# A change to a kernel

A Trainium2 kernel in raw Bass. Each change is traced through the code before it is run; then its result is given, and at the end why.

## The inputs

From the reference program:

~~~python
D_MODEL = 1024
BATCH = 1
SEQ = 256
DEPTH = 2
GRID_W = 64
CTX_LEN = 256
N_HEADS = 8
QK_NOPE = 64
QK_ROPE = 32
V_DIM = 64
Q_RANK = 384
KV_RANK = 256
QK_DIM = QK_NOPE + QK_ROPE
ROPE_BASE = 10000.0
Q_BLOCK = 128
CONV_WIDTH = 512
CONV_K = 3
FOURIER_GROUPS = 4
FOURIER_GROUP_CH = 128
FOURIER_WIDTH = FOURIER_GROUPS * FOURIER_GROUP_CH
N_EXPERTS = 32
TOP_K = 4
F_EXPERT = 256
F_SHARED = 256
ROUTED_SCALE = 2.5
N_BRANCHES = 3
EPS = 1e-6
KV_END = KV_RANK + QK_ROPE
Q_END = KV_END + Q_RANK
CB_END = Q_END + CONV_WIDTH
CC_END = CB_END + CONV_WIDTH
CX_END = CC_END + CONV_WIDTH
FOUR_END = CX_END + FOURIER_WIDTH
PROJ_WIDTH = FOUR_END + N_BRANCHES * D_MODEL
kernel_name = "hybrid_mla_conv_fourier_moe_dit"
_drawn_inputs = setup_inputs
def setup_inputs(seed: int = 0) -> dict:
    key = jax.random.key(seed)
    ks = jax.random.split(key, 29)
    f32 = jnp.float32
    def nrm(k, shape, scale):
        return jax.random.normal(k, shape, f32) * scale
    D, L = D_MODEL, DEPTH
    return {
        "x": nrm(ks[0], (BATCH, SEQ, D), 1.0),
        "c": nrm(ks[1], (BATCH, D), 1.0),
        "ctx": nrm(ks[2], (BATCH, CTX_LEN, D), 1.0),
        "c_ctx": nrm(ks[3], (D,), 1.0),
        "w_ada": nrm(ks[4], (L, D, 6 * D), 0.5 * D ** -0.5),
        "b_ada": nrm(ks[5], (L, 6 * D), 0.02),
        "g_pre_mix": 1.0 + nrm(ks[6], (L, D), 0.02),
        "g_post_mix": 1.0 + nrm(ks[7], (L, D), 0.02),
        "g_pre_ffn": 1.0 + nrm(ks[8], (L, D), 0.02),
        "g_post_ffn": 1.0 + nrm(ks[9], (L, D), 0.02),
        "w_in": nrm(ks[10], (L, D, PROJ_WIDTH), D ** -0.5),
        "b_gate": nrm(ks[11], (L, N_BRANCHES * D), 0.02),
        "g_q": 1.0 + nrm(ks[12], (L, Q_RANK), 0.02),
        "w_uq": nrm(ks[13], (L, Q_RANK, N_HEADS * QK_DIM), Q_RANK ** -0.5),
        "g_kv": 1.0 + nrm(ks[14], (L, KV_RANK), 0.02),
        "w_ukv": nrm(ks[15], (L, KV_RANK, N_HEADS * (QK_NOPE + V_DIM)), KV_RANK ** -0.5),
        "w_mla_out": nrm(ks[16], (L, N_HEADS * V_DIM, D), (N_HEADS * V_DIM) ** -0.5),
        "conv_w": nrm(ks[17], (L, CONV_K, CONV_WIDTH), CONV_K ** -0.5),
        "w_conv_out": nrm(ks[18], (L, CONV_WIDTH, D), CONV_WIDTH ** -0.5),
        "w_four_out": nrm(ks[19], (L, FOURIER_WIDTH, D), FOURIER_WIDTH ** -0.5),
        "w_out": nrm(ks[20], (L, D, D), D ** -0.5),
        "w_router": nrm(ks[21], (L, D, N_EXPERTS), D ** -0.5),
        "b_router": nrm(ks[22], (L, N_EXPERTS), 0.01),
        "w_gate_e": nrm(ks[23], (L, N_EXPERTS, D, F_EXPERT), D ** -0.5),
        "w_up_e": nrm(ks[24], (L, N_EXPERTS, D, F_EXPERT), D ** -0.5),
        "w_down_e": nrm(ks[25], (L, N_EXPERTS, F_EXPERT, D), F_EXPERT ** -0.5),
        "w_gate_s": nrm(ks[26], (L, D, F_SHARED), D ** -0.5),
        "w_up_s": nrm(ks[27], (L, D, F_SHARED), D ** -0.5),
        "w_down_s": nrm(ks[28], (L, F_SHARED, D), F_SHARED ** -0.5),
    }
def setup_inputs(seed=0):
    import zlib
    import numpy as np
    out = dict(_drawn_inputs(seed))
    spreads = {}
    factors = {'g_post_ffn': 4.169, 'b_gate': 3.202, 'g_q': 8.0, 'g_kv': 8.0}
    for name, (base, spread) in spreads.items():
        noise = np.random.default_rng([zlib.crc32(name.encode()), seed]).standard_normal(out[name].shape)
        drawn = base * np.exp(spread * noise) if base else spread * noise
        out[name] = __import__('jax').numpy.asarray(drawn.astype(out[name].dtype))
    for name, factor in factors.items():
        out[name] = (out[name] * factor).astype(out[name].dtype)
    return out
~~~

## The kernel

This version passes the check below. Parts that the changes do not touch are left out, as marked.

~~~python
import numpy as np
import concourse.bass as bass
from concourse import mybir
from concourse.alu_op_type import AluOpType as ALU
from contextlib import ExitStack
DM, DEPTH, GRID_W = 1024, 2, 64
H, NOPE, ROPE, VD = 8, 64, 32, 64
QK = NOPE + ROPE
QR, KVR = 384, 256
CONV = 512
FG, FC = 4, 128
NE, TOPK, FE = 32, 4, 256
ROUTED_SCALE, EPS = 2.5, 1e-6
ROPE_BASE = 10000.0
P = 128
KC = DM // P
NTILE = 4
# ... lines 18 to 22 left out
BANKS = 8
ATT_SCALE = QK ** -0.5
ACTIVE = [NTILE, 2]
CAP = [P, P // 2]
# ... lines 27 to 29 left out
UNROLL = 4
BLOCKS = NE // UNROLL
# ... lines 32 to 50 left out
def attention_steps(l):
    units = attention_units(l)
    last = ACTIVE[l] // 2 - 1
# ... lines 54 to 155 left out
def hybrid_layers(nc, I, C, out):
# ... lines 157 to 160 left out
    def sb(name, shape, dt=f32):
        return ctx.enter_context(nc.sbuf_tensor(name, shape, dt))
    def sb_over(name, shape, first, views):
        with ExitStack() as lent:
            if first:
                lent.enter_context(nc.sbuf_tensor(name + "_skip", [P, first], f32))
            under = [lent.enter_context(nc.sbuf_tensor(n, size, f32r)) for n, size in views]
        return (sb(name, shape), *under)
    def one(name):
        return ctx.enter_context(nc.semaphore(name))
    def by_layer(name):
        return [one(f"{name}_{l}") for l in range(DEPTH)]
    with ctx:
        xres = sb("xres", [P, NTILE, DM])
        hT, h_lo = sb_over("hT", [P, KC, NTILE * P], 0, [("h_lo", [P, KC, NTILE * P])])
        ring, ring_lo = sb_over("ring", [P, SLOTS, 4096], 0, [("ring_lo", [P, SLOTS, 4096])])
        bT, bT_lo = sb_over("bT", [P, 4, 512], 0, [("bT_lo", [P, 4, 512])])
        cT, br_hi = sb_over("cT", [P, 4, 512], 0, [("br_hi", [P, 4, 512])])
        fT, fT_lo = sb_over("fT", [P, 4, 512], 0, [("fT_lo", [P, 4, 512])])
        tmp2 = sb("tmp2", [P, 2, 512])
        qkv, m_lo, qk_lo = sb_over("qkv", [P, 8192], 0, [("m_lo", [P, KC, 512]), ("qk_lo", [P, 4096])])
# ... lines 182 to 264 left out
        cols = lambda a, b: route[:, a:b].rearrange("p (t e) -> p t e", e=NE)
# ... lines 266 to 270 left out
        row_of_item = m_lo[:, 4:8, :].rearrange("p a b -> p (a b)").rearrange("p (n c) -> p n c", c=P)
        id_of_item = oT_lo[:, :, :].rearrange("p a b -> p (a b)").rearrange("p (n c) -> p n c", c=P)
        absent = qkv[:, 512:512 + P]
        oh_tmp = tmp2[:, 0, :].rearrange("p (t k e) -> p t k e", t=NTILE, k=TOPK)
        turn = qkv[:, 640:640 + MAX_ITEMS]
        score_T = tmp2[0:NE, 1, :]
        silu_s = act_s = tmp2
        dn_s = hT[:, 0:4, :].rearrange("p a b -> p (a b)").rearrange("p (k n) -> p k n", k=2)
        diag = [[head[:, 512 * i + P * k:512 * i + P * k + P] for k in range(TOPK)] for i in range(2)]
        late_junk = oT_b[:, 0:DM]
        acc = qkv[:, 0:4096].rearrange("p (t d) -> p t d", t=NTILE)
        hrow = [(probs_b if t < 2 else probsT_b)[:, DM * (t % 2):DM * (t % 2) + DM] for t in range(NTILE)]
        tab = wr[:, :, :].rearrange("p k e -> p (k e)").bitcast(u32)
        row_y = tab[:, 0:P + 1]
        row_g = [head[:, 1536:1537 + P].bitcast(u32), oT_b[:, 512:513 + P].bitcast(u32)]
        item_col, item_expert = tab[0:1, 136:136 + MAX_ITEMS], tab[0:1, 184:184 + MAX_ITEMS]
        wide = [DM, DM // 2]
        xg = [(probs_b if u < 2 else probsT_b)[:, DM * (u % 2):DM * (u % 2) + DM] for u in range(4)]
        xT = [oT_b[:, DM * j:DM * j + DM] for j in range(2)]
        x_hi = [oT_lo[:, 2 * j:2 * j + 2, :].rearrange("p a b -> p (a b)") for j in range(2)]
        x_lo = [h_lo[:, 4 + 2 * j:6 + 2 * j, :].rearrange("p a b -> p (a b)") for j in range(2)]
        pair = lambda w, j: w[:, :, 2 * j:2 * j + 2, :]
        e_hi = m_lo[:, :, :].rearrange("p k (a n) -> p a k n", a=2)
# ... lines 294 to 299 stand in the diff
        dn = [w.rearrange("p (k n) -> p k n", k=2) for w in
              (cT[:, :, :].rearrange("p a b -> p (a b)"), fT[:, :, :].rearrange("p a b -> p (a b)"),
               qkv[:, 4096:6144], qkv[:, 6144:8192])]
        picked = [[part_.rearrange("p (k d) -> p k d", k=2) for part_ in halves] for halves in
# ... lines 304 to 310 left out
        ada_d = [nc.dram_tensor(f"ada_{l}", (2, 6 * DM), f32, kind="Internal").ap() for l in range(DEPTH)]
        grow_d = [nc.dram_tensor(f"grow_{l}", (4, DM), f32, kind="Internal").ap() for l in range(DEPTH)]
        h_rows = scratch("h_rows", lambda l: (P * ACTIVE[l], DM), f32)
        y_rows = scratch("y_rows", lambda l: (P * ACTIVE[l] * TOPK, DM), f32)
        ps = ctx.enter_context(nc.psum_tensor("ps", [P, BANKS * 512], f32))
        psum_full = one("psum_full")
        emptied = {"act": one("emptied_by_act"), "dve": one("emptied_by_dve")}
        x_loaded = [one("x_loaded"), one("ctx_loaded")]
        consts_loaded, out_stored = one("consts_loaded"), one("out_stored")
        slot_loaded = {i: one(f"slot_loaded_{i}") for i in ("0", "0b", "1", "1b", "2", "2b", "3", "3b", "r2")}
        by_buffer = lambda name: [[one(f"{name}_{l}_{u}") for u in range(UNROLL)] for l in range(DEPTH)]
        gu_loaded, dn_loaded = by_buffer("gu_loaded"), by_buffer("dn_loaded")
        x_gathered, y_stored = by_buffer("x_gathered"), by_buffer("y_stored")
        params_loaded = by_layer("params_loaded")
        dft_loaded = one("dft_loaded")
        cond_loaded = one("cond_loaded")
# ... lines 327 to 337 left out
        conv_ready = by_layer("conv_ready")
        kpe_ready = one("kpe_ready")
        qrope_ready = one("qrope_ready")
        max_ready = by_layer("max_ready")
        prob_ready = by_layer("prob_ready")
        h_hi_ready, h_lo_ready = by_layer("h_hi_ready"), by_layer("h_lo_ready")
        w_hi_ready, w_lo_ready = by_layer("w_hi_ready"), by_layer("w_lo_ready")
        br_hi_ready, br_lo_ready = by_layer("br_hi_ready"), by_layer("br_lo_ready")
        v_hi_ready, v_lo_ready = by_layer("v_hi_ready"), by_layer("v_lo_ready")
        merged = by_layer("merged")
        x_updated = by_layer("x_updated")
        mask_ready = one("mask_ready")
        tri_loaded = one("tri_loaded")
        id_ready = one("id_ready")
        needed_ready = one("needed_ready")
        turn_ready = one("turn_ready")
        rows_ready = one("rows_ready")
        now_ready = by_layer("now_ready")
        h_stored = one("h_stored")
        sdn_loaded = one("sdn_loaded")
        acc_full, diag_ready = one("acc_full"), one("diag_ready")
        xt_full = by_layer("xt_full")
        gu_full = by_layer("gu_full")
        gu_part, e_hi_ready, e_lo_ready = one("gu_part"), one("e_hi_ready"), one("e_lo_ready")
        at_full = by_layer("at_full")
        y_full = by_layer("y_full")
        xt_act, xt_dve = by_layer("xt_act"), by_layer("xt_dve")
# ... lines 365 to 371 stand in the diff
        def wait_full(eng, *key):
            eng.wait_ge(psum_full, G.at[key] + 1)
        def wait_emptied(eng, *key):
            owner, n = G.emptied_at[G.at[key]]
            eng.wait_ge(emptied[owner], n)
        def bank(*key):
            b = G.at[key] % BANKS
            return ps[:, 512 * b:512 * b + 512]
        stream = []
        item_at, last_reader, loads, before = {}, [], [], []
# ... lines 382 to 397 left out
        area_lo = {"0": ring_lo[:, 0, :], "1": ring_lo[:, 1, :], "2": qk_lo[:, :], "3": ring_lo[:, 3, :]}
        first_item = []
# ... lines 400 to 405 left out
        for l in range(DEPTH):
            at = lambda w, k0, k1: w.rearrange("(k p) n -> p k n", p=P)[:, :, k0:k1]
            at_h = lambda w, k0, k1: w.rearrange("(p k) n -> p k n", k=KC)[:, :, k0:k1]
            last = ACTIVE[l] - 1
# ... lines 410 to 527 left out
        def _(sp):
            rows_of = lambda a: a.rearrange("(t p) d -> p t d", p=P)
            more = None
            def load_item(n):
                key, _, _, src, at_slot = stream[n]
                for kind, who in before[n]:
                    if kind == "psum":
                        wait_full(sp, *who)
                    elif kind == "piece":
                        wait_summed(sp, who)
                    else:
                        sp.wait_ge(gu_full[0], more * UNROLL + (NE - UNROLL + 1 + who))
                sp.dma_start(slot(*key), src).then_inc(slot_loaded[at_slot], 16)
            for l in range(DEPTH):
                act = ACTIVE[l]
                for n in range(first_item[l] + (3 if l else 0), first_item[l + 1]):
                    load_item(n)
                    m = n - first_item[l]
                    if l == 0 and m < 2:
                        sp.dma_start(xres[:, 2 * m:2 * m + 2, :], rows_of((I["x"][0], I["ctx"][0])[m])).then_inc(x_loaded[m], 16)
                def load_gate_up(u, b, e, first=False):
                    if not first:
                        sp.wait_ge(gu_full[l], 4 * b + u - 3)
                    elif u == 0:
                        wait_full(sp, l, "y", 2, KC - 1)
                    elif u < 3:
                        wait_full(sp, l, "out", act - 1, 1)
                    else:
                        wait_full(sp, l, "sgu", 1, 1)
                    src = lambda w: w[l][bass.ds(e, 1)].rearrange("a (p k) n -> p (a k n)", k=KC)
                    flat = lambda a: gu[u][:, a, :, :].rearrange("p k n -> p (k n)")
                    sp.dma_start(flat(0), src(I["w_gate_e"])).then_inc(gu_loaded[l][u], 16)
                    sp.dma_start(flat(1), src(I["w_up_e"])).then_inc(gu_loaded[l][u], 16)
                def load_down(u, b, e, first=False):
                    if not first:
                        sp.wait_ge(y_full[l], 4 * b + u - 3)
                    elif u < 2:
                        wait_full(sp, l, "y", 2, KC - 1)
                    else:
                        wait_full(sp, l, "h", 2, KC - 1)
                    sp.dma_start(dn[u], I["w_down_e"][l][bass.ds(e, 1)].rearrange("a (k p) n -> p (a k) n", p=P))\
                        .then_inc(dn_loaded[l][u], 16)
# ... lines 570 to 572 left out
                wait_full(sp, l, "out", act - 1, 1)
                sp.dma_start(tri, C["tri"]).then_inc(tri_loaded, 16)
                by_p = lambda w: w.rearrange("(p k) n -> p (k n)", k=KC)
                w = ring[:, SLOTS - 1, :].rearrange("p (a n) -> p a n", a=2)
                sp.dma_start(w[:, 0, :], by_p(I["w_gate_s"][l])).then_inc(shared_loaded, 16)
                sp.dma_start(w[:, 1, :], by_p(I["w_up_s"][l])).then_inc(shared_loaded, 16)
# ... lines 579 to 583 left out
                wait_emptied(sp, l, "items")
                more = sp.value_load(more_u[0:1, 0:1], min_val=0, max_val=4)
                with nc.sync.Fori(1, more + BLOCKS) as b:
                    for u in range(UNROLL):
                        e = sp.value_load(item_expert[:, bass.ds(4 * b + u, 1)], min_val=0, max_val=NE - 1)
                        load_gate_up(u, b, e)
                        load_down(u, b, e)
                sp.dma_start(dn_s, I["w_down_s"][l].rearrange("(k p) n -> p k n", p=P)).then_inc(sdn_loaded, 16)
                if l == 0:
                    for n in range(first_item[1], first_item[1] + 3):
                        load_item(n)
                for u in range(UNROLL):
                    sp.wait_ge(y_stored[l][u], more * 16 + 16 * BLOCKS)
                for t in range(act):
                    for i in range(2):
                        sp.dma_start(picked[t][i], y_rows[l].rearrange("(t p k) d -> t p k d", p=P, k=TOPK)[t][:, 2 * i:2 * i + 2, :])\
                            .then_inc(picked_loaded[t][i], 16)
            for t in range(2):
                sp.wait_ge(x_updated[DEPTH - 1], ACTIVE[DEPTH - 1] + t + 1)
                sp.dma_start(rows_of(out[0])[:, t, :], xres[:, t, :]).then_inc(out_stored, 16)
            sp.wait_ge(out_stored, 32)
        @block.gpsimd
        def _(pool):
# ... lines 607 to 624 left out
            for l in range(DEPTH):
# ... lines 626 to 640 left out
                def load_cols(lc):
                    for n in range(2):
                        pool.wait_ge(row_stored[n], 8 * (len(EARLY) + lc * len(ORDER)))
                    for s in range(2):
                        n_v = 6 if s == 0 or lc == 0 else 2
                        pool.dma_start(raw_col[lc][:, s, 2 - 2 * lc:n_v, :],
                                       ada_d[lc][s, DM * (2 - 2 * lc):DM * n_v].rearrange("(v p k) -> p v k", p=P, k=KC)).then_inc(cols_loaded, 16)
# ... lines 648 to 655 left out
                else:
                    pool.wait_ge(grow_stored, 48)
                    for n in range(2):
                        pool.dma_start(Grow[:, n, 0, :], grow_d[1][n:n + 1, :].to_broadcast([P, DM])).then_inc(grow_loaded, 16)
# ... lines 660 to 679 left out
                more = pool.value_load(more_u[0:1, 0:1], min_val=0, max_val=4)
                split = P // CAP[l]
# ... lines 682 to 696 left out
                    copied((16 * b + 4 * u - 7) if not first else 2 * u + 1)
                    pool.indirect_dma_start(out=xg[u][:, 0:wide[l]], out_offset=None, in_=source,
                                            in_offset=bass.IndirectOffsetOnAxis(ap=now_g[:, u:u + 1], axis=0),
                                            bounds_check=n_g, oob_is_err=False).then_inc(x_gathered[l][u], 16)
# ... lines 701 to 708 stand in the diff
                                            in_=y_e[u % 2][:, 0:wide[l]], in_offset=None,
                                            bounds_check=n_y, oob_is_err=False).then_inc(y_stored[l][u], 16)
                for u in range(UNROLL):
                    gather(u, 0, first=True)
                with nc.gpsimd.Fori(1, more + BLOCKS) as b:
                    for u in range(UNROLL):
                        gather(u, b)
                        store(u, b - 1, 16 * b + 4 * u - 5)
                for u in range(UNROLL):
                    store(u, more + (BLOCKS - 1), more * (4 * UNROLL) + (4 * NE - 7 + 2 * u))
        @block.scalar
        def _(act_e):
# ... lines 721 to 726 left out
            def square_at(l, src, into, width, over):
                act_e.wait_ge(ssq_ready[l], all_squares[l])
                all_squares[l] += 1
                nc.scalar.activation(over[:, 0:width], src, ACT.Square, accum_out=ssq[:, into:into + 1])\
# ... lines 731 to 735 left out
            for l in range(DEPTH):
                act = ACTIVE[l]
                n_tok = P * act
                def take_sums(*key):
                    for lc, c in chunks_after(l, *key):
# ... lines 741 to 745 left out
                        nc.scalar.activation(row, bank("sum", lc, c)[0:S, :], ACT.Copy).then_inc(emptied["act"], 1)
# ... lines 747 to 775 left out
                for k in range(KC):
                    nc.scalar.activation(h_hi[:, k, 0:n_tok], hT[:, k, 0:n_tok], ACT.Copy).then_inc(h_hi_ready[l], 1)
                def split_in(i):
                    if i < len(IN_TILES):
                        if i >= 2:
                            wait_full(act_e, l, *IN_TILES[i - 2])
                        nc.scalar.activation(in_hi(i), in_columns(act_e, l, i), ACT.Copy).then_inc(w_hi_ready[l], 1)
                for t in range(NTILE):
                    wait_full(act_e, l, "kv", t)
                    square(bank(l, "kv", t)[:, 0:KVR], 4 + t, KVR)
                    nc.scalar.activation(kvlat[:, t, :], bank(l, "kv", t)[:, 0:KV_END], ACT.Copy).then_inc(emptied["act"], 1)
                for t in range(act):
# ... lines 788 to 791 left out
                    nc.scalar.activation(qlat[:, t, :], bank(l, "q", t)[:, 0:QR], ACT.Copy).then_inc(emptied["act"], 1)
# ... lines 793 to 808 left out
                for t in range(NTILE):
                    for j in range(2):
# ... lines 811 to 813 left out
                        nc.scalar.activation(vtok[:, t, 4 * j:4 * j + 4, :], src[:, :, NOPE:], ACT.Copy).then_inc(emptied["act"], 1)
                        take_sums("kvup", t, j)
                n = 0
                for f in range(FG):
                    for s in range(act // 2):
                        wait_full(act_e, l, "four1", f, s)
                        nc.scalar.activation(four_ab[n], bank(l, "four1", f, s), ACT.Copy).then_inc(emptied["act"], 1)
# ... lines 821 to 823 left out
                for kind, u in attention_steps(l):
                    h, s = units[u]
                    if kind == "T":
                        wait_full(act_e, l, "qT", h)
                        nc.scalar.activation(headT[0:QK, h % 2, 0, 0:n_tok], bank(l, "qT", h)[0:QK, 0:n_tok],
                                             ACT.Copy).then_inc(emptied["act"], 1)
# ... lines 830 to 839 left out
                    elif kind == "PT":
                        nk = 4 if s == 0 else 2
                        wait_full(act_e, l, "PT", h, s, 1)
                        nc.scalar.activation(probsT[:, u % 2, 0:nk, P:2 * P],
                                             bank(l, "PT", h, s, 1)[:, 0:P * nk].rearrange("p (k q) -> p k q", q=P),
                                             ACT.Copy).then_inc(emptied["act"], 1)
                    else:
                        take_sums("O", h, s)
                def split_gate(n):
                    if n < 3 * KC:
                        if n >= 2:
                            wait_full(act_e, l, "g", *divmod(n - 2, KC))
                        nc.scalar.activation(w_hi[:, n % 2, :, :], gate_columns(act_e, l, n), ACT.Copy).then_inc(w_hi_ready[l], 1)
# ... lines 853 to 855 left out
                def split_branch(n):
# ... lines 857 to 860 left out
                    nc.scalar.activation(v_hi[:, :, :], w, ACT.Copy).then_inc(v_hi_ready[l], 1)
# ... lines 862 to 889 left out
                for j in range(2):
                    wait_arrived(act_e, l, "out", j)
                    for k in range(KC):
                        if j == 0:
                            act_e.wait_ge(merged[l], KC + k + 1)
                            nc.scalar.activation(h_hi[:, k, 0:n_tok], mT[:, k, 0:n_tok], ACT.Copy).then_inc(h_hi_ready[l], 1)
                        w, high, _ = out_weights(l, j, k)
                        nc.scalar.activation(high, w, ACT.Copy).then_inc(w_hi_ready[l], 1)
# ... lines 898 to 912 left out
                nc.scalar.activation(score_T[:, 0:n_tok], bank(l, "rt")[0:NE, 0:n_tok], ACT.Sigmoid).then_inc(emptied["act"], 1)
# ... lines 914 to 921 left out
                def split_pairs(u, b, n=None):
                    act_e.wait_ge(gu_loaded[0][u], 32 * b + 32)
                    for j in range(4):
                        if n is None or n >= 1:
                            if j < 3:
                                act_e.wait_ge(gu_part, 12 * b + (3 * u + j - 2))
                            else:
                                act_e.wait_ge(gu_full[0], 4 * b + u)
                        nc.scalar.activation(pair(e_hi, j), pair(gu[u], j), ACT.Copy).then_inc(e_hi_ready, 1)
                for f in range(2):
# ... lines 932 to 934 left out
                    wait_full(act_e, l, "sgu", f, 0)
                    nc.scalar.activation(silu_s[:, f, 0:n_tok], bank(l, "sgu", f, 0)[:, 0:n_tok], ACT.Silu).then_inc(emptied["act"], 1)
                wait_emptied(act_e, l, "items")
                more = nc.scalar.value_load(more_u[0:1, 0:1], min_val=0, max_val=4)
                half = wide[l] // 2
                fw = CAP[l] * 2
                def take_x(u, b, n=None):
                    act_e.wait_ge(xt_full[l], 4 * b + u + 1)
                    if n is None or n >= 2:
                        act_e.wait_ge(gu_full[l], 4 * b + u - 1)
                    if l == 0:
                        nc.scalar.activation(x_hi[u % 2], ps[:, 1024:2048], ACT.Copy).then_inc(xt_act[l], 1)
                        return
                    nc.scalar.activation(xT[u % 2][:, 0:half], ps[:, 1024:1024 + half], ACT.Copy).then_inc(xt_act[l], 1)
                def silus(u, b, n=None):
                    act_e.wait_ge(gu_full[l], 4 * b + u + 1)
                    if n is None or n >= 2:
                        act_e.wait_ge(a_ready[l], 4 * b + u - 1)
                    nc.scalar.activation(silu_e[u % 2][:, 0:fw], ps[:, 512 * (u % 2):512 * (u % 2) + fw], ACT.Silu)\
                        .then_inc(silu_ready[l], 1)
                def take_y(u, b, n=None):
# ... lines 956 to 979 stand in the diff
                        if n >= 1:
                            silus(n - 1, 0, n - 1)
                        if n >= 2:
                            take_y(n - 2, 0, n - 2)
                    with nc.scalar.Fori(1, more + BLOCKS) as b:
                        for u in range(UNROLL):
                            take_x(u, b)
# ... lines 987 to 993 stand in the diff
                    square_at(l, acc_of_tile(t) if t in by_product[l] else acc[:, t, :], t, DM, late_junk)
                    root_at(l, t, t + 1)
                def next_square(t):
                    act_e.wait_ge(x_updated[l], act + t + 1)
                    act_e.wait_ge(ssq_ready[l], all_squares[l])
                    square_at(l + 1, xres[:, t, :], t, DM, late_junk)
# ... lines 1000 to 1014 left out
        def _(pe):
# ... lines 1016 to 1030 left out
            for l in range(DEPTH):
# ... lines 1032 to 1103 left out
                for t in range(act):
                    dst = group(l, "q", t)
                    w = arrived(l, "q")
                    chain(dst[:, 0:QR], [(hT[:, k, tile(t)], w[:, k, :]) for k in range(KC)]).then_inc(psum_full, 1)
                    sum_chunks("q", t)
                for i, (name, f) in enumerate(IN_TILES):
                    dst = group(l, name, f)
                    pe.wait_ge(w_lo_ready[l], i + 1)
                    for k in range(KC):
                        if i == 0:
                            pe.wait_ge(h_lo_ready[l], k + 1)
                        hi, lo = in_hi(i)[:, k, :], in_lo(l, i)[:, k, :]
# ... lines 1116 to 1206 left out
                for b in range(3):
                    for dc in range(KC):
# ... lines 1209 to 1211 left out
                        for k in range(KC):
                            hi, lo = w_hi[:, n % 2, k, :], gate_lo(l, n)[:, k, :]
# ... lines 1214 to 1219 left out
                        for c in range(4):
                            if dc == 0:
                                pe.wait_ge(br_lo_ready[l], 4 * b + c + 1)
                            hi, lo = v_hi[:, c, :], v_lo[:, c, :]
# ... lines 1224 to 1228 left out
                for t in range(act):
                    for j in range(2):
                        dst = group(l, "out", t, j)
                        for k in range(KC):
# ... lines 1233 to 1237 left out
                            hi, lo = h_hi[:, k, tile(t)], m_lo[:, k, tile(t)]
# ... lines 1239 to 1260 left out
                def shared_in(f, a):
# ... lines 1262 to 1264 left out
                    chain(dst[:, 0:n_tok], [(w[:, a, k, P * f:P * f + P], hT[:, k, 0:n_tok]) for k in range(KC)]).then_inc(psum_full, 1)
# ... lines 1266 to 1297 left out
                wait_emptied(pe, l, "sgu", 1, 0)
                wait_emptied(pe, l, "sgu", 1, 1)
                more = nc.tensor.value_load(more_u[0:1, 0:1], min_val=0, max_val=4)
                narrow = CAP[l] < P
# ... lines 1302 to 1310 left out
                def gate_up(u, b):
                    o = 512 * (u % 2)
                    if not narrow:
                        pe.wait_ge(xt_dve[l], 4 * b + u + 1)
                        for k in range(KC):
                            if k % 2 == 0:
                                pe.wait_ge(e_lo_ready, 16 * b + (4 * u + k // 2 + 1))
                            hi, lo = x_hi[u % 2][:, tile(k)], x_lo[u % 2][:, tile(k)]
                            nc.tensor.matmul(ps[:, o:o + 512], hi, e_hi[:, :, k, :], start=k == 0, stop=False)
                            nc.tensor.matmul(ps[:, o:o + 512], hi, gu_lo[u][:, :, k, :], start=False, stop=False)
                            ins = nc.tensor.matmul(ps[:, o:o + 512], lo, e_hi[:, :, k, :], start=False, stop=k == KC - 1)
                            if k % 2 and k < KC - 1:
                                ins.then_inc(gu_part, 1)
                        ins.then_inc(gu_full[l], 1)
# ... lines 1325 to 1329 left out
                    for k in range(KC):
                        xk = x[:, P * (k % 4) + 64 * (k // 4):P * (k % 4) + 64 * (k // 4) + 64]
                        for f in range(2):
                            w = gu[u][:, :, k, P * f:P * f + P]
                            ins = nc.tensor.matmul(ps[64 * f:64 * f + 64, o:o + 256], xk, w, start=k == 0,
                                                   stop=k == KC - 1, skip_group_check=True)
                    ins.then_inc(gu_full[l], 1)
                def transpose_a(u, b, n=None):
                    pe.wait_ge(a_ready[l], 4 * b + u + 1)
                    if n is None or n >= 1:
                        pe.wait_ge(at_ready[l], 4 * b + u)
                    for f in range(1 if narrow else 2):
                        ins = nc.tensor.transpose(ps[:, 2048 + P * f:2048 + P * f + P], a_e[u % 2][:, tile(f)], ident[:, :])
                    ins.then_inc(at_full[l], 1)
                def down(u, b, n=None):
                    pe.wait_ge(at_ready[l], 4 * b + u + 1)
# ... lines 1346 to 1359 stand in the diff
                    ins.then_inc(y_full[l], 1)
                for n in range(UNROLL):
                    transpose_x(n, 0, n)
                    if n >= 2:
# ... lines 1364 to 1368 left out
                with nc.tensor.Fori(1, more + BLOCKS) as b:
                    for u in range(UNROLL):
# ... lines 1371 to 1374 left out
                last = more + (BLOCKS - 1)
                transpose_a(2, last)
                gate_up(3, last)
                down(2, last)
                transpose_a(3, last)
                down(3, last)
                pe.wait_ge(sdn_loaded, 16 * (l + 1))
# ... lines 1382 to 1389 stand in the diff
                    if t in by_sum[l]:
                        ins.then_inc(acc_full, 1)
                for i, t in enumerate(by_product[l]):
                    pe.wait_ge(diag_ready, (len(by_product[0]) * l + i + 1) * TOPK)
# ... lines 1394 to 1401 left out
        def _(dve):
# ... lines 1403 to 1409 left out
            for l in range(DEPTH):
# ... lines 1411 to 1506 left out
                def split_in(i):
                    if i < len(IN_TILES):
                        w = in_columns(dve, l, i)
                        dve.wait_ge(w_hi_ready[l], i + 1)
                        V.tensor_tensor(in_lo(l, i), w, in_hi(i).bitcast(f32), ALU.subtract).then_inc(w_lo_ready[l], 1)
# ... lines 1512 to 1647 left out
                def split_branch(n):
# ... lines 1649 to 1651 left out
                    V.tensor_tensor(v_lo[:, :, :], w, v_hi[:, :, :].bitcast(f32), ALU.subtract).then_inc(v_lo_ready[l], 1)
                    if dc == 0:
                        for c in range(4):
                            dve.wait_ge(br_hi_ready[l], 4 * b + c + 1)
                            V.tensor_tensor((oT_lo, bT_lo, fT_lo)[b][:, c, 0:n_tok], (oT, bT, fT)[b][:, c, 0:n_tok],
                                            br_hi[:, c, 0:n_tok].bitcast(f32), ALU.subtract).then_inc(br_lo_ready[l], 1)
# ... lines 1658 to 1680 left out
                for j in range(2):
                    wait_arrived(dve, l, "out", j)
                    for k in range(KC):
# ... lines 1684 to 1689 left out
                        V.tensor_tensor(low, w, high.bitcast(f32), ALU.subtract).then_inc(w_lo_ready[l], 1)
# ... lines 1691 to 1781 left out
                def activate_shared(f):
                    wait_full(dve, l, "sgu", f, 1)
                    wait_emptied(dve, l, "sgu", f, 0)
                    V.tensor_tensor(act_s[:, f, 0:n_tok], bank(l, "sgu", f, 1)[:, 0:n_tok], silu_s[:, f, 0:n_tok], ALU.mult)\
# ... lines 1786 to 1790 left out
                def split_pairs(u, b):
                    for j in range(4):
                        dve.wait_ge(e_hi_ready, 16 * b + (4 * u + j + 1))
                        V.tensor_tensor(pair(gu_lo[u], j), pair(gu[u], j), pair(e_hi, j).bitcast(f32), ALU.subtract).then_inc(e_lo_ready, 1)
# ... lines 1795 to 1798 left out
                more = V.value_load(more_u[0:1, 0:1], min_val=0, max_val=4)
                half = wide[l] // 2
                fw = CAP[l] * 2
                def take_x(u, b, n=None):
                    if l == 0:
                        dve.wait_ge(xt_act[l], 4 * b + u + 1)
                        V.tensor_tensor(x_lo[u % 2], ps[:, 1024:2048], x_hi[u % 2].bitcast(f32), ALU.subtract).then_inc(xt_dve[l], 1)
                        return
                    dve.wait_ge(xt_full[l], 4 * b + u + 1)
                    if n is None or n >= 2:
                        dve.wait_ge(gu_full[l], 4 * b + u - 1)
                    V.tensor_copy(xT[u % 2][:, half:2 * half], ps[:, 1536:1536 + half]).then_inc(xt_dve[l], 1)
                def take_aT(u, b, n=None):
# ... lines 1812 to 1838 stand in the diff
                    with nc.vector.Fori(1, more + BLOCKS) as b:
# ... lines 1840 to 1850 stand in the diff
                        if n >= 2:
# ... lines 1852 to 1870 stand in the diff
                def combine(t):
                    wait_acc(dve, l, t)
                    for k in range(TOPK):
                        dve.wait_ge(picked_loaded[t][k // 2], 16 * (l + 1))
# ... lines 1875 to 1879 left out
                def add_experts(t):
                    mean_square(1, [(t, t + 1, DM)])
# ... lines 1882 to 1940 left out
    arrays, I, C = {}, {}, {}
# ... lines 1942 to 1950 left out
~~~

## The check

Each version is built for the chip and then run in the instruction-level simulator with its race detector on. The run must end, and the outputs must be finite and agree with the reference within bounds. A version can fail by a data race, a semaphore race, a deadlock, NaN or inf, wrong values, a read of memory that it has not written, or a refusal by the build. The simulator fills memory that was never written with NaN and refuses most reads of bytes that still belong to an earlier tile.

## Change 1, to the kernel above

~~~diff
--- before.py
+++ after.py
@@ -294,6 +294,11 @@
         silu_e = [head[:, 256 * j:256 * j + 256] for j in range(2)]
         a_e = [head[:, 512 + 256 * j:768 + 256 * j] for j in range(2)]
         aT_e = [head[:, 1024 + 256 * j:1280 + 256 * j] for j in range(2)]
+        aT_hi, aT_lo = ([h_lo[:, 2 + i, 256 * j:256 * j + 256] for j in range(2)] for i in range(2))
+        d_hi = h_lo[:, 0:2, :]
+        d_lo = [w.rearrange("p (k n) -> p k n", k=2)[:, :, 0:512] for w in
+                (br_hi[:, :, :].rearrange("p a b -> p (a b)"), fT_lo[:, :, :].rearrange("p a b -> p (a b)"),
+                 qk_lo[:, 0:2048], qk_lo[:, 2048:4096])]
         y_e = [bT[:, 2 * j:2 * j + 2, :].rearrange("p a b -> p (a b)") for j in range(2)]
         gu = [ring[:, u, :].rearrange("p (a k n) -> p a k n", a=2, k=KC) for u in range(UNROLL)]
         gu_lo = [ring_lo[:, u, :].rearrange("p (a k n) -> p a k n", a=2, k=KC) for u in range(UNROLL)]
@@ -365,7 +370,8 @@
         silu_ready = by_layer("silu_ready")
         a_ready = by_layer("a_ready")
         at_ready = by_layer("at_ready")
-        y_act, y_dve = by_layer("y_act"), by_layer("y_dve")
+        y_act = by_layer("y_act")
+        at_hi_ready, d_hi_ready, d_lo_ready = one("at_hi_ready"), one("d_hi_ready"), one("d_lo_ready")
         picked_loaded = [[one(f"picked_loaded_{t}_{i}") for i in range(2)] for t in range(NTILE)]
         combined = one("combined")
         held_set, dve_step = one("held_set"), one("dve_step")
@@ -701,8 +707,6 @@
                 def store(u, b, copies):
                     n = column(u, b)
                     pool.wait_ge(y_act[l], 4 * b + u + 1)
-                    if l == 0:
-                        pool.wait_ge(y_dve[l], 4 * b + u + 1)
                     nc.gpsimd.tensor_copy(now_y[:, u:u + 1], row_y[:, bass.ds(n, 1)]).then_inc(now_ready[l], 1)
                     copied(copies)
                     pool.indirect_dma_start(out=target, out_offset=bass.IndirectOffsetOnAxis(ap=now_y[:, u:u + 1], axis=0),
@@ -956,24 +960,44 @@
                     act_e.wait_ge(y_full[l], 4 * b + u + 1)
                     if n is None or n >= 2:
                         act_e.wait_ge(y_stored[l][(u - 2) % 4], 16 * b + (16 if u >= 2 else 0))
-                    nc.scalar.activation(y_e[u % 2][:, 0:512], ps[:, 3072:3584], ACT.Copy).then_inc(y_act[l], 1)
+                    width = DM if l == 0 else 512
+                    nc.scalar.activation(y_e[u % 2][:, 0:width], ps[:, 3072:3072 + width], ACT.Copy).then_inc(y_act[l], 1)
+                def take_aT_high(u, b):
+                    act_e.wait_ge(at_full[0], 4 * b + u + 1)
+                    nc.scalar.activation(aT_hi[u % 2], ps[:, 2048:2304], ACT.Copy).then_inc(at_hi_ready, 1)
+                def split_down(u, b):
+                    act_e.wait_ge(dn_loaded[0][u], 16 * b + 16)
+                    nc.scalar.activation(d_hi, dn[u][:, :, 0:512], ACT.Copy).then_inc(d_hi_ready, 1)
                 last = more + (BLOCKS - 1)
                 if l == 0:
                     for n in range(UNROLL):
                         take_x(n, 0, n)
+                        if n == 2:
+                            wait_full(act_e, l, "sgu", 1, 1)
+                        if n >= 2:
+                            take_aT_high(n - 2, 0)
                         if n >= 3:
                             take_y(n - 3, 0, n - 3)
+                        if n >= 2:
+                            split_down(n - 2, 0)
                         if n >= 1:
                             split_pairs(n, 0, n)
                             silus(n - 1, 0, n - 1)
                     with nc.scalar.Fori(1, more + BLOCKS) as b:
                         for u in range(UNROLL):
                             take_x(u, b)
+                            take_aT_high((u - 2) % 4, b - (u < 2))
                             take_y((u - 3) % 4, b - (u < 3))
+                            split_down((u - 2) % 4, b - (u < 2))
                             split_pairs(u, b)
                             silus((u - 1) % 4, b - (u < 1))
+                    take_aT_high(2, last)
                     take_y(1, last)
+                    split_down(2, last)
                     silus(3, last)
+                    take_aT_high(3, last)
+                    take_y(2, last)
+                    split_down(3, last)
                 else:
                     for n in range(UNROLL):
                         take_x(n, 0, n)
@@ -987,7 +1011,7 @@
                             silus((u - 1) % 4, b - (u < 1))
                             take_y((u - 2) % 4, b - (u < 2))
                     silus(3, last)
-                take_y(2, last)
+                    take_y(2, last)
                 take_y(3, last)
                 def add_square(t):
                     wait_combined(act_e, l, t)
@@ -1346,14 +1370,19 @@
                     pe.wait_ge(dn_loaded[l][u], 16 * b + 16)
                     if n is None or n >= 1:
                         pe.wait_ge(y_act[l], 4 * b + u)
-                        if not narrow:
-                            pe.wait_ge(y_dve[l], 4 * b + u)
+                    if not narrow:
+                        for f in range(2):
+                            nc.tensor.matmul(ps[:, 3584:4096], aT_e[u % 2][:, tile(f)], dn[u][:, f, 512:1024], start=f == 0, stop=f == 1)
+                        pe.wait_ge(d_lo_ready, 4 * b + u + 1)
+                        for f in range(2):
+                            hi, lo = aT_hi[u % 2][:, tile(f)], aT_lo[u % 2][:, tile(f)]
+                            nc.tensor.matmul(ps[:, 3072:3584], hi, d_hi[:, f, :], start=f == 0, stop=False)
+                            nc.tensor.matmul(ps[:, 3072:3584], hi, d_lo[u][:, f, :], start=False, stop=False)
+                            ins = nc.tensor.matmul(ps[:, 3072:3584], lo, d_hi[:, f, :], start=False, stop=f == 1)
+                        ins.then_inc(y_full[l], 1)
+                        return
                     for f in range(2):
                         for c in range(2):
-                            if not narrow:
-                                ins = nc.tensor.matmul(ps[:, 3072 + 512 * c:3584 + 512 * c], aT_e[u % 2][:, tile(f)],
-                                                       dn[u][:, f, 512 * c:512 * c + 512], start=f == 0, stop=f == 1)
-                            else:
                                 ins = nc.tensor.matmul(ps[64 * c:64 * c + 64, 3072:3584], aT_e[u % 2][:, 64 * f:64 * f + 64],
                                                        dn[u][:, f, 512 * c:512 * c + 512], start=f == 0, stop=f == 1,
                                                        skip_group_check=True)
@@ -1382,8 +1411,6 @@
                 for t in by_sum[l] + by_product[l]:
                     if t == act - 1:
                         pe.wait_ge(y_act[l], more * UNROLL + NE)
-                        if not narrow:
-                            pe.wait_ge(y_dve[l], more * UNROLL + NE)
                     for hf in range(2):
                         ins = chain(acc_of_tile(t)[:, 512 * hf:512 * hf + 512],
                                     [(act_s[:, f, tile(t)], dn_s[:, f, 512 * hf:512 * hf + 512]) for f in range(2)])
@@ -1812,27 +1839,30 @@
                     dve.wait_ge(at_full[l], 4 * b + u + 1)
                     if n is None or n >= 2:
                         dve.wait_ge(y_full[l], 4 * b + u - 1)
-                    V.tensor_copy(aT_e[u % 2][:, 0:fw], ps[:, 2048:2048 + fw]).then_inc(at_ready[l], 1)
+                    ins = V.tensor_copy(aT_e[u % 2][:, 0:fw], ps[:, 2048:2048 + fw])
+                    if l:
+                        ins.then_inc(at_ready[l], 1)
+                def take_aT_low(u, b):
+                    dve.wait_ge(at_hi_ready, 4 * b + u + 1)
+                    V.tensor_tensor(aT_lo[u % 2], ps[:, 2048:2304], aT_hi[u % 2].bitcast(f32), ALU.subtract).then_inc(at_ready[0], 1)
+                def split_down(u, b):
+                    dve.wait_ge(d_hi_ready, 4 * b + u + 1)
+                    V.tensor_tensor(d_lo[u], dn[u][:, :, 0:512], d_hi.bitcast(f32), ALU.subtract).then_inc(d_lo_ready, 1)
                 def activate(u, b, n=None):
                     dve.wait_ge(silu_ready[l], 4 * b + u + 1)
                     if n is None or n >= 2:
                         dve.wait_ge(at_full[l], 4 * b + u - 1)
                     o = 512 * (u % 2) + fw
                     V.tensor_tensor(a_e[u % 2][:, 0:fw], ps[:, o:o + fw], silu_e[u % 2][:, 0:fw], ALU.mult).then_inc(a_ready[l], 1)
-                def take_y(u, b, n=None):
-                    if CAP[l] == P:
-                        dve.wait_ge(y_full[l], 4 * b + u + 1)
-                        if n is None or n >= 2:
-                            dve.wait_ge(y_stored[l][(u - 2) % 4], 16 * b + (16 if u >= 2 else 0))
-                        V.tensor_copy(y_e[u % 2][:, 512:1024], ps[:, 3584:4096]).then_inc(y_dve[l], 1)
                 last = more + (BLOCKS - 1)
                 if l == 0:
                     for n in range(UNROLL):
                         if n >= 2:
                             take_aT(n - 2, 0, n - 2)
                         take_x(n, 0, n)
-                        if n >= 3:
-                            take_y(n - 3, 0, n - 3)
+                        if n >= 2:
+                            take_aT_low(n - 2, 0)
+                            split_down(n - 2, 0)
                         if n >= 1:
                             split_pairs(n, 0)
                             activate(n - 1, 0, n - 1)
@@ -1840,11 +1870,13 @@
                         for u in range(UNROLL):
                             take_aT((u - 2) % 4, b - (u < 2))
                             take_x(u, b)
-                            take_y((u - 3) % 4, b - (u < 3))
+                            take_aT_low((u - 2) % 4, b - (u < 2))
+                            split_down((u - 2) % 4, b - (u < 2))
                             split_pairs(u, b)
                             activate((u - 1) % 4, b - (u < 1))
                     take_aT(2, last)
-                    take_y(1, last)
+                    take_aT_low(2, last)
+                    split_down(2, last)
                 else:
                     for n in range(UNROLL):
                         take_x(n, 0, n)
@@ -1852,19 +1884,17 @@
                             take_aT(n - 2, 0, n - 2)
                         if n >= 1:
                             activate(n - 1, 0, n - 1)
-                        if n >= 2:
-                            take_y(n - 2, 0, n - 2)
                     with nc.vector.Fori(1, more + BLOCKS) as b:
                         for u in range(UNROLL):
                             take_x(u, b)
                             take_aT((u - 2) % 4, b - (u < 2))
                             activate((u - 1) % 4, b - (u < 1))
-                            take_y((u - 2) % 4, b - (u < 2))
                     take_aT(2, last)
                 activate(3, last)
-                take_y(2, last)
                 take_aT(3, last)
-                take_y(3, last)
+                if l == 0:
+                    take_aT_low(3, last)
+                    split_down(3, last)
                 for i, t in enumerate(by_product[l]):
                     for k in range(TOPK):
                         V.tensor_scalar(diag[i][k], ident[:, :], pick_w[:, t, k:k + 1], None, ALU.mult).then_inc(diag_ready, 1)
~~~

### Trace

1. Hunks in order.
- Views: `aT_hi`, `aT_lo` on `h_lo` planes 2 and 3; `d_hi` on `h_lo[:, 0:2, :]`; `d_lo` on `br_hi`, `fT_lo`, `qk_lo`.
- Semaphores: `y_dve` goes; `at_hi_ready`, `d_hi_ready`, `d_lo_ready` come.
- Pool: `store` loses the `y_dve` wait.
- ACT: `take_y` copies 1024 columns (banks 6 and 7) in layer 0; new `take_aT_high` (bank 4) and `split_down`.
- PE: layer 0 `down` writes bank 7 plainly and bank 6 as three split products; both `y_dve` waits go.
- DVE: `take_aT` increments `at_ready` only in layer 1; new `take_aT_low` and `split_down`; `take_y` goes.

2. Where do the new views lie? `sb_over` allocates the views, leaves the stack, then allocates the named tensor at the same place, so `h_lo` lies byte for byte on `hT`. `br_hi` lies on `cT`, `fT_lo` on `fT`, and `qk_lo` on `qkv[:, 4096:8192]`, after the 4096 columns of `m_lo`. No space is added.

3. Is `d_lo[u]` a clash with `dn[u]`? `dn[0]` is `cT` as two rows of 1024 and `d_lo[0]` is columns 0:512 of each row, the same bytes. `V.tensor_tensor(d_lo[u], dn[u][:, :, 0:512], d_hi.bitcast(f32), ALU.subtract)` is elementwise in place, with identical patterns, as `gu_lo` on `gu` already is. The tensor-tensor operation has no mode that splits one source over two ports. Columns 512:1024 remain for the plain matmul. The reload of `dn[u]` waits `y_full[l] >= 4 * b + u - 3`, after the matmuls that read them. This place is sound.

4. Can the new waits form a cycle? From the PE tail, the order is transpose a(i-2), gate_up(i-1), down(i-2). ACT at i=6 does x(6), high(4), y(3), d(4), pairs(6), silu(5). y(3) needs down(3), one PE turn earlier. down(4) needs `y_act >= 4`, given by y(3), and `d_lo_ready >= 5`, given by DVE `split_down` of item 4, which needs only `d_hi_ready >= 5` and precedes DVE pairs(6). gate_up(5) needs pairs(5), already issued. The first trips skip y until n=3: at n=2, high(0) and d(0) need transpose a(0), the load and the last sgu chain. In the tail, y(1), d(2), silu(3), high(3), y(2), d(3), y(3) match PE's down(2), a(3), down(3). The middle PE loop lines are left out, but nothing printed makes a cycle.

5. Is `d_hi`, a single buffer, overwritten under a reader? For item 4, `take_y` of item 3 comes first on ACT and waits `y_full >= 4`; item 3's matmuls are then complete, since `y_full` sits on the last one and PE matmuls complete in order. DVE's read of item 3 was passed by the PE through `d_lo_ready >= 4`. `aT_hi` for item 4 reuses item 2's half, whose `y_full >= 3` was waited one turn before. `aT_lo` follows `take_aT`, which waits `y_full`. These orders close among the expert items.

6. Do first writes to `h_lo` planes 0 to 3 meet the shared expert's reads of `hT`? `if n == 2: wait_full(act_e, l, "sgu", 1, 1)` stands before the first `take_aT_high`, and the sgu chains are the readers printed. DVE's `aT_lo` follows `at_hi_ready`. That end is covered.

7. Who else uses those planes at the other end? `dn_s = hT[:, 0:4, :]...` is columns 0:2048 of `hT`, exactly `d_hi` (planes 0, 1), `aT_hi` (2) and `aT_lo` (3). `x_lo` begins at plane 4, clear of it. The SP issues `sp.dma_start(dn_s, ...)` directly after its Fori loop, and the diff leaves that line alone. What has the SP waited on by then? With more=0 the last trip is b=7, u=3: `gu_full[l] >= 4*7+3-3 = 28` and `y_full[l] >= 28`. So items 0 to 27 are finished; items 28 to 31 are not. DMA issue of the weights for item 31 has only been started. The `dn_s` DMA then goes out with no further wait.

8. What do items 28 to 31 still do? ACT writes `d_hi` four more times, ACT and DVE write `aT_hi` and `aT_lo`, DVE reads `d_hi`, and PE reads all three in `down`. No one of these waits `sdn_loaded`; the only printed wait is PE's `pe.wait_ge(sdn_loaded, 16 * (l + 1))` after `down(3, last)`. SP waits nothing that those accesses increment: `y_full >= 28` against a final 32. The DMA write of 2048 columns is therefore unordered with the writes and reads of four items. With more=4 the numbers are 44 and 48; the gap is the same. In the version before, planes 0 to 3 were idle through the loop, so this early load was harmless. This is a real unordered overlap. Its consequence, if values were reached, would be a damaged `d_hi` or `w_down_s` replaced in part by expert data.

9. Are there PSUM bank conflicts? DVE `take_aT` reads `ps[:, 2048:2304]` after `at_full >= 4b+u+1`. ACT `take_aT_high` reads the same columns after the same `at_full` count. `take_aT_low` does wait `at_hi_ready`, but it comes later than `take_aT`; nothing orders `take_aT` against `take_aT_high`. Both read bank 4 on the same partitions. The Trainium skill's PSUM page says two engines on one bank and quadrant at once raise a collision, reads against reads included. For item 0 both engines reach it after their x step, in whatever order; the overlap is possible on every item. This is a second conflict of the same kind, earlier in time.

10. Do the removed `y_dve` waits leave holes? In layer 0 ACT copies both banks 6 and 7, then increments `y_act`; `store`, PE `down` and the acc chain all wait `y_act`. ACT writes `y_e` after `y_stored`. In layer 1 the old DVE `take_y` did nothing, as CAP is 64. The wide copy spans two banks as `ps[:, 1024:2048]` does. `take_y(2, last)` runs in both branches.

11. Does `take_aT` without an increment leave PE unordered on `aT_e`? The later `take_aT_low` on the same in-order DVE carries `at_ready`, before PE's matmul on bank 7. The low subtraction reads one PSUM input and one SBUF input, which is allowed. Each bank has its own `start` on the first matmul.

12. Weighing. The build shows no illegal operand and the waits advance. Two unordered accesses remain: the bank 4 reads by ACT and DVE, possible for each item, and the `dn_s` load over `d_hi`, `aT_hi` and `aT_lo`, unordered on every schedule because SP knows only of 28 items out of 32. A race detector is expected to report the second at the latest; wrong values would come only behind it. The forecast is a data race.

Verdict before the run: it fails with a data race (chance of passing: 4 in 100).

### Result

The version failed with a data race.

~~~text
PsumBankConflict: PSUM bank conflict (core 0): Activation READ(ps) and the earlier DVE READ(ps) both use PSUM bank 4, partitions 0-31, and nothing orders them: the earlier instruction is DVE instruction #795 and engine Activation is only synchronized with DVE instructions through #794.
Prior Instruction I-10870 : DVE TensorCopy wait:S[at_full_0]>=1 out=[dt.float32@head_set+1024:[[2048, 128], [1, 256]]] in=[dt.float32@ps_set+2048:[[4096, 128], [1, 256]]] 
Current Instruction I-2435 : ACT Activation wait:S[at_full_0]>=1 out=[dt.float32r@h_lo_set+1024:[[4096, 128], [1, 256]]] in=[dt.float32@ps_set+2048:[[4096, 128], [1, 256]], 0, 1, 0] func=ActivationFunctionType.Copy  update:S[at_hi_ready]++1
~~~

## Trying a fix

Step 9 found this fault: DVE #795 is `take_aT` and the ACT read is `take_aT_high`, both admitted by `at_full_0 >= 1` to bank 4. The DVE copy must follow `at_hi_ready`. Steps 7 and 8 found the unguarded `dn_s` load, mended with it.

~~~diff
--- before.py
+++ after.py
@@ -595,4 +595,6 @@
                         load_gate_up(u, b, e)
                         load_down(u, b, e)
+                if l == 0:
+                    sp.wait_ge(y_full[0], more * UNROLL + NE)
                 sp.dma_start(dn_s, I["w_down_s"][l].rearrange("(k p) n -> p k n", p=P)).then_inc(sdn_loaded, 16)
                 if l == 0:
@@ -1838,4 +1840,6 @@
                 def take_aT(u, b, n=None):
                     dve.wait_ge(at_full[l], 4 * b + u + 1)
+                    if l == 0:
+                        dve.wait_ge(at_hi_ready, 4 * b + u + 1)
                     if n is None or n >= 2:
                         dve.wait_ge(y_full[l], 4 * b + u - 1)
~~~

ACT now finishes each bank 4 read before DVE starts its own, and `at_ready` still closes both before the next transpose. ACT's turn up to `take_aT_high` needs only earlier DVE turns, so no cycle appears. The final `y_full` count covers every use of `d_hi`, `aT_hi` and `aT_lo` before `dn_s` arrives, and PE reaches it before waiting for `sdn_loaded`. Left-out users of the views, or other orderings hidden by the early stop, remain the main risk. Chance of passing: 80 in 100.

The patched version passed the check.

The run confirms that the patched program meets no reported race and ends with values in bounds; it was not run on a chip. The patch cures the bank conflict. Among the overlaps that it gives up in layer 0 are the DVE copy with ACT's preceding steps, and the `dn_s` load with the last four items, which are 28 to 31 when `more` is 0. The hunk that guards the `dn_s` load was not tested alone. The forecast's statement that no cycle appears leaned partly on left-out PE lines; the run met none.

## Why change 1 failed

Two engines may not use one PSUM bank and quadrant at the same time, reads against reads included. The rule is the message's and that of the Trainium skill's PSUM page. A wait on the producer orders each reader after the producer only. Before the change DVE alone read these columns of bank 4 in the expert loop.

The page measured an error status and mostly wrong data for colliding readers, so the results on a chip could be wrong wherever the reads overlap. That overlap was not run here.

For the `dn_s` load the rule is that a DMA write must come after the last use of the bytes it fills. The SP's own waits covered the weight buffers, not these planes. They were safe before because planes 0 to 3 were idle through the expert loop. The new wait on the full `y_full` count supplies the order, since each item's last matmul follows that item's uses of the three views.

The trace in hindsight. The forecast was right. Step 9 decided it: same bank, same `at_full` count, and "nothing orders `take_aT` against `take_aT_high`".

Its phrase "both engines reach it after their x step" is false for DVE. At n = 2 DVE runs `take_aT(0)` before `take_x(2)`; only ACT runs its `take_x(2)` first. The finding does not depend on it.

The second fault, steps 7 and 8, was reported by no run, since the first run stopped at the bank conflict and the patched version already orders the load. The printed waits bear it out: 28 against 32 when `more` is 0.

Steps 4 and 6 leaned on left-out PE lines. The patched version ran to its end in the kept order of steps, so no cycle showed.

To carry over. When a second engine is added on a PSUM bank and quadrant, as a reader or as a writer, check that some chain of waits orders its access against the other engine's; a shared wait on the producer does not order two readers. When scratch is put on an idle buffer, check also which later DMA fills that buffer and which items it has waited for.
